# A change to a kernel

A Trainium2 kernel in raw Bass. Each change is traced through the code before it is run; then its result is given, and at the end why.

## The inputs

From the reference program:

~~~python
D_MODEL = 1024
BATCH = 1
SEQ = 1024
DEPTH = 2
GRID_W = 64
CTX_LEN = 256
HEAD_DIM = 64
ROPE_THETA = 10000.0
EPS = 1e-6
ATTN_SCALE = HEAD_DIM ** -0.5
Q_BLOCK = 128
ATT_WIDTH = D_MODEL // 2
ATT_HEADS = ATT_WIDTH // HEAD_DIM
ATT_KV_HEADS = ATT_HEADS // 4
ATT_GROUP = ATT_HEADS // ATT_KV_HEADS
ATT_KV_WIDTH = ATT_KV_HEADS * HEAD_DIM
POOL_WINDOWS = (2, 4, 8, 16)
POOL_WIDTH = D_MODEL // 4
POOL_GROUP_DIM = POOL_WIDTH // len(POOL_WINDOWS)
NA_WIDTH = D_MODEL // 4
NA_HEADS = NA_WIDTH // HEAD_DIM
NA_KH_MAX = 8
NA_KW = 16
MIX_WIDTH = ATT_WIDTH + POOL_WIDTH + NA_WIDTH
IN_SPLITS = (ATT_WIDTH, ATT_KV_WIDTH, ATT_KV_WIDTH, ATT_WIDTH,
             POOL_WIDTH, POOL_WIDTH,
             NA_WIDTH, NA_WIDTH, NA_WIDTH, NA_WIDTH)
IN_OFFSETS = tuple(int(o) for o in np.cumsum((0,) + IN_SPLITS))
IN_WIDTH = IN_OFFSETS[-1]
SPLIT_POINTS = IN_OFFSETS[1:-1]
DEPTH_2 = 1
CHUNK = 64
PLE_DIM = 256
FOX_HEADS = 8
FOX_HEAD_DIM = 64
RWKV_HEADS = 8
DECAY_LORA = 64
def setup_inputs(seed=0):
    out = dict(first_inputs(seed))
    for name, value in second_inputs(seed + 1).items():
        if name != "x":
            out[name + "_2"] = value
    return out
def setup_inputs(seed=0):
    import zlib
    import numpy as np
    out = dict(_drawn_inputs(seed))
    spreads = {}
    factors = {'att_q_gain': 8.0,
     'att_k_gain': 8.0,
     'pool_scale': 3.705,
     'na_q_gain': 8.0,
     'na_k_gain': 8.0,
     'na_rpb': 8.0,
     'k_k_2': 3.84,
     'gn_g_2': 4.255,
     'gn_b_2': 22.029,
     'g_ple_2': 200.0,
     'g_ffn_2': 3.304,
     'conv_b_2': 3.218,
     'p_2': 8.0,
     'w_ple_gate_2': 8.0,
     'w_ple_up_2': 8.0}
    for name, (base, spread) in spreads.items():
        noise = np.random.default_rng([zlib.crc32(name.encode()), seed]).standard_normal(out[name].shape)
        drawn = base * np.exp(spread * noise) if base else spread * noise
        out[name] = __import__('jax').numpy.asarray(drawn.astype(out[name].dtype))
    for name, factor in factors.items():
        out[name] = (out[name] * factor).astype(out[name].dtype)
    return out
~~~

## The kernel

This version passes the check below. Parts that the changes do not touch are left out, as marked.

~~~python
from contextlib import ExitStack
import concourse.bass as bass
import numpy as np
from concourse import mybir
ACT = mybir.ActivationFunctionType
ALU = mybir.AluOpType
AX_X = mybir.AxisListType.X
F32 = mybir.dt.float32
F32R = mybir.dt.float32r
P = 128
D = 1024
KD = D // P
# ... lines 13 to 24 left out
NORM_TILES = 8
# ... lines 26 to 28 left out
CHUNK = 64
# ... lines 30 to 40 left out
def constants():
# ... lines 42 to 80 left out
    spread = np.zeros((2 * NORM_TILES, NORM_TILES, P), np.float32)
    for tile in range(NORM_TILES):
        for h in range(2):
            pick[h * HD:(h + 1) * HD, tile, 2 * tile + h] = 1.0 / HD
            spread[2 * tile + h, tile, h * HD:(h + 1) * HD] = 1.0
    running = np.ones((P, SEQ), np.float32)
    running[:, ::CHUNK] = 0.0
    return {
        "c_minus_row": minus_row, "c_running": running, "c_pick": pick, "c_spread": spread,
# ... lines 90 to 96 left out
        self.eng, self.sem, self.n = eng, sem, 0
# ... lines 98 to 101 left out
class Program:
    def __init__(self, nc, ins, out, stack):
        self.nc, self.ins, self.out, self.stack = nc, ins, out, stack
        self.acc = stack.enter_context(nc.psum_tensor("acc", [P, 2, 3 * BANK], F32))
        self.aux = stack.enter_context(nc.psum_tensor("aux", [P, 2, BANK], F32))
        self.names = 0
        self.semaphores = []
    def sbuf(self, st, name, shape, dtype=F32, side="left"):
        self.names += 1
        return st.enter_context(self.nc.sbuf_tensor(f"{name}_{self.names}", shape, dtype, side=side))
# ... lines 112 to 115 left out
    def pair(self, st, name, shape, side="left"):
        return (self.sbuf(st, name + "_hi", shape, F32R, side), self.sbuf(st, name + "_lo", shape, F32R, side))
    def sem(self, name):
        self.names += 1
        self.semaphores.append(self.nc.alloc_semaphore(f"{name}_{self.names}"))
        return self.semaphores[-1]
# ... lines 122 to 141 left out
    def __init__(self, pg, st, nk, ahead=None):
# ... lines 143 to 155 left out
    def __init__(self, pg, st, nk, tiles, raw=None, side="left", extra=(), parts=None):
        self.pg, self.tiles, self.extra = pg, tiles, extra
# ... lines 158 to 241 left out
def multiply(pg, pe, w, rhs, acc, chunks, nk, acc_ready, acc_free, n, turns=1, maker=None, beside=None):
# ... lines 243 to 304 left out
def gemm_store(pg, w_of, n, rhs, z, chunks, nk=KD, func=None, loads=()):
# ... lines 306 to 335 left out
def gemm_residual(pg, cn, w_of, n, rhs, x, parts, nk, store=None, squares=None, maker_in=None, beside_in=None, x_source=None, ahead=None, following=None, late=False):
# ... lines 337 to 339 left out
    with ExitStack() as st:
# ... lines 341 to 348 left out
        mean_ready, rms_ready, inverted = pg.sem("mean_ready"), pg.sem("rms_ready"), pg.sem("inverted")
# ... lines 350 to 352 left out
        with nc.Block() as block:
# ... lines 354 to 399 left out
            def _(dve):
# ... lines 401 to 431 left out
                elif squares:
# ... lines 433 to 436 left out
                    nc.vector.reciprocal(pg.rstd[:, 0:width // P], pg.rstd[:, 0:width // P]).then_inc(inverted, 1)
                    dve.wait_ge(inverted, 1)
            @block.scalar
            def _(act):
# ... lines 441 to 445 left out
                for t in range(n_here if store is not None or squares else 0):
# ... lines 447 to 453 left out
                    if beside and t >= 2:
                        beside.keep(act, t - 2)
# ... lines 456 to 466 left out
class Norm:
    def __init__(self, pg, cn, x, h, gain, u, rstd_all):
        self.pg, self.cn, self.x, self.h, self.gain, self.u, self.rstd_all = pg, cn, x, h, gain, u, rstd_all
        self.spread = pg.sem("x_spread")
# ... lines 471 to 481 left out
    def tensor(self, pe):
        nc, pg = self.pg.nc, self.pg
        for c in range(2):
# ... lines 485 to 487 left out
            mm.then_inc(self.spread, 1)
    def scalar(self, act):
        nc, pg = self.pg.nc, self.pg
        hi, lo = self.h
        for c in range(2):
            act.wait_ge(self.spread, c + 1)
# ... lines 494 to 516 left out
def part_tiles(pg, tiles, dst, loads=()):
# ... lines 518 to 539 left out
def head_norm(pg, cn, jobs, width, rope):
# ... lines 541 to 544 left out
    with ExitStack() as st:
        sq = pg.sbuf(st, "squares", [P, 2, width])
        pick = pg.sbuf(st, "pick", [P, NORM_TILES, 2 * NORM_TILES])
        spread = pg.sbuf(st, "spread", [2 * NORM_TILES, NORM_TILES, P])
        rstd = pg.sbuf(st, "rstd", [heads, width])
        if rope:
            turned, level = pg.sbuf(st, "turned", [P, SEQ]), pg.sbuf(st, "level", [P, SEQ])
        loaded, sq_ready, sq_used = pg.sem("operands_loaded"), pg.sem("squares_ready"), pg.sem("squares_used")
        rms_ready, inverted, spread_ready, normed = pg.sem("rms_ready"), pg.sem("inverted"), pg.sem("spread_ready"), pg.sem("normed")
        rot_ready, rot_used, level_ready, done = pg.sem("rot_ready"), pg.sem("rot_used"), pg.sem("level_ready"), pg.sem("done")
        with nc.Block() as block:
            @block.sync
            def _(sp):
                sp.dma_start(pick[:], I["c_pick"]).then_inc(loaded, 16)
                sp.dma_start(spread[:], I["c_spread"]).then_inc(loaded, 16)
# ... lines 560 to 568 left out
            def _(pe):
# ... lines 570 to 576 left out
                def spread_row(j):
                    if j == 0:
                        pe.wait_ge(inverted, 1)
                    if j >= 2:
                        pe.wait_ge(normed, j - 1)
                    for c0, cw in chunks:
                        mm = nc.tensor.matmul(pg.acc[:, j % 2, c0:c0 + cw], spread[0:heads, j, :], rstd[:, c0:c0 + cw],
# ... lines 584 to 598 left out
            def _(dve):
                dve.wait_ge(rms_ready, 1)
                nc.vector.reciprocal(rstd[:], rstd[:]).then_inc(inverted, 1)
# ... lines 602 to 606 left out
                def turn(j):
# ... lines 608 to 611 left out
                    nc.vector.tensor_tensor(turned[:], flat(pg.aux[:]), cn["sin"][:], ALU.mult).then_inc(rot_used, 1)
                    dve.wait_ge(rot_used, j + 1)
                    dve.wait_ge(level_ready, j + 1)
                    nc.vector.tensor_tensor(z[:, 0:SEQ], level[:], turned[:], ALU.add).then_inc(done, 1)
# ... lines 616 to 635 left out
def pair_attention(pg, cn, pairs, q_cols, totals, ring, first_idle, beside=None, mask=None, parts=None):
# ... lines 637 to 708 left out
    with ExitStack() as st:
# ... lines 710 to 723 left out
        out_copied, summed, inverted = pg.sem("out_copied"), pg.sem("summed"), pg.sem("inverted")
        spread, divided = pg.sem("spread"), pg.sem("divided")
# ... lines 726 to 743 left out
        with nc.Block() as block:
            @block.tensor
            def _(pe):
# ... lines 747 to 805 left out
                def values(e):
                    p, blk, i, t, q0, qn, skip, masked = exps[e]
                    pe.wait_ge(exp_done, per_exp * (e + 1))
                    if i == 0 and blk >= 2:
                        pe.wait_ge(inverted, 4 * (blk - 1))
# ... lines 811 to 814 left out
                def sums(blk):
                    first, last, p, q0, qn = blocks[blk]
                    pe.wait_ge(out_copied, blk + 1)
# ... lines 818 to 838 left out
            def _(act):
# ... lines 840 to 855 left out
                def copy_out(blk):
                    first, last, p, q0, qn = blocks[blk]
                    act.wait_ge(added, last + 1)
                    nc.scalar.copy(pairs[p].q[:, q0:q0 + qn], outs[blk % 2][:, 0:qn]).then_inc(out_copied, 1)
# ... lines 860 to 881 left out
                for b in part_last:
                    first, last, p, q0, qn = blocks[b]
                    act.wait_ge(divided, b + 1)
                    nc.scalar.copy(parts[0][:, p, q0:q0 + qn], pairs[p].q[:, q0:q0 + qn]).then_inc(part_rounded, 1)
            @block.vector
            def _(dve):
# ... lines 888 to 927 left out
                def invert(blk, piece):
# ... lines 929 to 931 left out
                    if piece == 0 and blk >= 1:
                        dve.wait_ge(divided, blk)
                    nc.vector.reciprocal(inverse[:, cols], outs[blk % 2][:, cols]).then_inc(inverted, 1)
                    if piece == 3:
                        dve.wait_ge(inverted, 4 * blk + 4)
                        out = pairs[p].q[:, q0:q0 + qn]
                        nc.vector.tensor_tensor(out, out, inverse[:, 0:qn], ALU.mult).then_inc(divided, 1)
# ... lines 939 to 950 left out
                dve.wait_ge(divided, len(blocks))
# ... lines 952 to 958 left out
            def _(pool):
# ... lines 960 to 965 left out
                for e in sorted(pool_adds):
# ... lines 967 to 984 left out
                    for b in part_after.get(e, ()):
                        first, last, p, q0, qn = blocks[b]
                        out, hi, lo = (ap[:, q0:q0 + qn] for ap in (pairs[p].q, parts[0][:, p], parts[1][:, p]))
                        pool.wait_ge(divided, b + 1)
# ... lines 989 to 993 left out
def attention_operands(pg, cn, l, mix, na, v_tok, k_twice, k_rest, table, inner, gates_in):
# ... lines 995 to 998 left out
    groups = []
    for t0 in range(0, n_tiles, 4):
        m = min(4, n_tiles - t0)
        groups.append(([mix[:, 5, t * P:(t + 1) * P] for t in range(t0, t0 + m)], v_tok[:, t0:t0 + m, :]))
    for j in range(2):
        for t0 in range(0, n_tiles, 4):
            m = min(4, n_tiles - t0)
            cols = na[:, 4 + j, t0 * P:(t0 + m) * P]
            groups.append(([na[:, 4 + j, t * P:(t + 1) * P] for t in range(t0, t0 + m)], cols.rearrange("p (a n) -> p a n", n=P)))
    with ExitStack() as st:
# ... lines 1009 to 1013 left out
        turned, copied, rounded, rest_cleared = pg.sem("turned"), pg.sem("turn_copied"), pg.sem("keys_rounded"), pg.sem("rest_cleared")
# ... lines 1015 to 1018 left out
        with nc.Block() as block:
# ... lines 1020 to 1029 left out
            def _(pe):
                def turn(g):
                    tiles, dst = groups[g]
# ... lines 1033 to 1036 left out
                    mm.then_inc(turned, 1)
# ... lines 1038 to 1045 left out
                turn(0)
                turn(1)
                keep_busy(pg, pg.acc[:, 0], 16)
                pe.wait_ge(masks_loaded, 32)
                flip_head(0)
                flip_head(1)
                for g in range(2, len(groups)):
                    turn(g)
                    if g in (3, 5):
                        flip_head(g // 2 + 1)
                for i in range(2 if gates else 0):
                    gates.product(pe, i)
                    gates.turn(pe, i)
            @block.gpsimd
            def _(pool):
                for h in range(NA_HEADS):
                    nc.gpsimd.memset(diag[:, h], 0.0).then_inc(cleared, 1)
                for h in range(NA_HEADS):
                    pool.wait_ge(filled, h + 1)
                    if h:
                        pool.wait_ge(inner_made, 4 * h)
                    nc.gpsimd.tensor_copy(inner[:, h], table[:, h, 3:13]).then_inc(inner_made, 1)
                    pool.wait_ge(inner_made, 4 * h + 1)
                    nc.gpsimd.memset(inner[0:64, h, 8:10], -NEG).then_inc(inner_made, 1)
                    nc.gpsimd.memset(inner[64:P, h, 0:1], -NEG).then_inc(inner_made, 1)
                    nc.gpsimd.memset(inner[64:P, h, 9:10], -NEG).then_inc(inner_made, 1)
                pool.wait_ge(inner_made, 4 * NA_HEADS)
            @block.scalar
            def _(act):
                for i in range(2):
                    for half in range(2):
                        h = 2 * i + half
                        act.wait_ge(cleared, h + 1)
                        act.dma_start(diag[64:P, h, 1:16, :], diagonals(h)).then_inc(placed[h], 16)
                        nc.scalar.copy(k_twice[half * HD:(half + 1) * HD, i, :], k[i * HD:(i + 1) * HD]).then_inc(rounded, 1)
                for g, (tiles, dst) in enumerate(groups):
                    act.wait_ge(turned, g + 1)
                    nc.scalar.copy(dst, pg.aux[:, g % 2, 0:len(tiles) * P].rearrange("p (a n) -> p a n", n=P)).then_inc(copied, 1)
                for i in range(2 if gates else 0):
                    gates.keep(act, i)
                act.wait_ge(rounded, 4)
                act.wait_ge(copied, len(groups))
            @block.vector
            def _(dve):
                across = lambda m: m[:].unsqueeze(1).to_broadcast([P, NA_SLOTS, GRID_W])
                nc.vector.memset(full(k_rest[HD:HD + 1]), 1.0).then_inc(rest_cleared, 1)
                dve.wait_ge(masks_loaded, 32)
                nc.vector.tensor_scalar(fill[:], mask[:], 1.0, -NEG, ALU.add, ALU.mult).then_inc(own, 1)
                for i in range(2):
                    dve.wait_ge(rounded, 2 * i + 2)
                    nc.vector.tensor_tensor(k_rest[0:HD, i, :], k[i * HD:(i + 1) * HD], full(k_twice[i * HD:(i + 1) * HD, i, :]),
                                            ALU.subtract).then_inc(rest_parted, 1)
                dve.wait_ge(own, 1)
                for h in range(NA_HEADS):
                    dve.wait_ge(flipped, h + 1)
                    nc.vector.tensor_tensor(table[:, h], pg.acc[:, h % 2, 0:n].rearrange("p (a n) -> p a n", n=GRID_W),
                                            across(mask), ALU.mult).then_inc(masked, 1)
                    dve.wait_ge(masked, h + 1)
                    nc.vector.tensor_tensor(table[:, h], table[:, h], across(fill), ALU.add).then_inc(filled, 1)
                for i in range(2 if gates else 0):
                    gates.add(dve, i)
                if gates:
                    dve.wait_ge(gates.added, 2)
                dve.wait_ge(filled, NA_HEADS)
                dve.wait_ge(rest_parted, 2)
                dve.wait_ge(rest_cleared, 1)
def neighbour_attention(pg, cn, units, v_of, pooling_in, ahead):
    nc = pg.nc
    n = len(units)
    rows = (slice(0, HD), slice(HD, P))
    groups, by_dve, by_act, before = [], [], [], [0]
    for i, (p, qb, pieces, bias, tiles) in enumerate(units):
        for first in (0, 4):
            for hh in range(2):
                if first < len(tiles):
                    groups.append((i, hh, first, min(4, len(tiles) - first)))
                    (by_act if first else by_dve).append(len(groups) - 1)
        before.append(len(groups))
    width = [sum(cw for c0, cw, k0 in u[2]) for u in units]
    local_before = [sum(len(u[2]) > 1 for u in units[:i]) for i in range(n)]
# ... lines 1126 to 1137 stand in the diff
        ahead.begin()
        n_mixed = len(pooling.chunks)
        by_dve += [len(groups) + m for m in range(n_mixed)]
        def wait_copied(eng, count):
            eng.wait_ge(dve_copied, sum(g < count for g in by_dve))
            if any(g < count for g in by_act):
                eng.wait_ge(act_copied, sum(g < count for g in by_act))
        with nc.Block() as block:
            @block.sync
            def _(sp):
                pooling.sync(sp)
                ahead.fetch(sp)
            @block.tensor
            def _(pe):
                def scores(i):
                    q, k, pieces, bias, tiles = units[i]
                    if i == 1:
                        keep_busy(pg, banks[0], 8)
                    if i >= 1:
                        pe.wait_ge(exp_done, 2 * i)
                    for j, (c0, cw, k0) in enumerate(pieces):
                        for hh in range(2):
                            mm = nc.tensor.matmul(pg.acc[:, hh, c0:c0 + cw], q[rows[hh]], k[rows[hh], k0:k0 + cw], start=True, stop=True)
                            if j == max(0, len(pieces) - 2):
                                mm.then_inc(ctx_scored, 1)
                            elif j == len(pieces) - 1:
                                mm.then_inc(scored, 1)
                def turn(i):
                    for t in range(before[i], before[i + 1]):
                        _, hh, first, m = groups[t]
                        pe.wait_ge(exp_done, 2 * i + hh + 1)
                        if t >= 3:
                            wait_copied(pe, t - 2)
                        for j in range(m):
                            mm = nc.tensor.transpose(banks[t % 3][:, j * P:(j + 1) * P], probs[:, i % 2, hh, (first + j) * P:(first + j + 1) * P],
                                                     cn["ident"][:])
                        mm.then_inc(turned, 1)
                def values(i):
                    tiles = units[i][4]
                    wait_copied(pe, before[i + 1])
                    pe.wait_ge(inverted, 2 * i + 2)
                    if i >= 1:
                        pe.wait_ge(out_copied, i)
                    for hh in range(2):
                        nc.tensor.matmul(spread[rows[hh]], inv_sums[:, i % 2, hh:hh + 1].to_broadcast([P, HD]), cn["ident"][:], start=True, stop=True)
                    for j, t in enumerate(tiles):
                        for hh in range(2):
                            mm = nc.tensor.matmul(value[rows[hh]], v_of(i, t, hh), probs_t[:, i % 2, hh, j], start=(j == 0), stop=(j == len(tiles) - 1))
                    mm.then_inc(out_ready, 1)
                for i in range(n + 2):
                    if i < n:
                        scores(i)
                    if i >= 2:
                        values(i - 2)
                    if 1 <= i <= n:
                        turn(i - 1)
                    if i == n:
                        for m in range(n_mixed):
                            t = len(groups) + m
                            wait_copied(pe, t - 2)
                            pooling.mix(pe, m, banks[t % 3]).then_inc(turned, 1)
            @block.vector
            def _(dve):
                def invert(i, hh):
                    dve.wait_ge(exp_done, 2 * i + hh + 1)
                    if i >= 2:
                        dve.wait_ge(out_ready, i - 1)
                    nc.vector.reciprocal(inv_sums[:, i % 2, hh:hh + 1], sums[:, i % 2, hh:hh + 1]).then_inc(inverted, 1)
                def ctx_maximum(i, hh):
                    local = width[i] - CTX
                    dve.wait_ge(ctx_scored, 2 * i + hh + 1)
                    if local == 0:
                        nc.vector.tensor_reduce(neg_max[:, i % 2, hh:hh + 1], pg.acc[:, hh, 0:CTX], AX_X, ALU.min).then_inc(max_ready, 1)
                    else:
                        nc.vector.tensor_reduce(ctx_max[:, i % 2, hh:hh + 1], pg.acc[:, hh, local:width[i]], AX_X, ALU.min).then_inc(ctx_done, 1)
                def maximum(i, hh):
                    local = width[i] - CTX
                    if local:
                        dve.wait_ge(scored, 2 * local_before[i] + hh + 1)
                        dve.wait_ge(ctx_done, 2 * local_before[i] + hh + 1)
                        s = pg.acc[:, hh, 0:local]
                        nc.vector.tensor_tensor_reduce(s, s, units[i][3][hh], 1.0, ctx_max[:, i % 2, hh:hh + 1], ALU.add, ALU.min,
                                                       neg_max[:, i % 2, hh:hh + 1]).then_inc(max_ready, 1)
                def copy(t):
                    i, hh, first, m = groups[t]
                    dve.wait_ge(turned, t + 1)
# ... lines 1224 to 1232 stand in the diff
                            ctx_maximum(i, hh)
# ... lines 1234 to 1248 stand in the diff
                    act.wait_ge(max_ready, 2 * i + hh + 1)
                    if i >= 2:
                        act.wait_ge(turned, before[i - 1])
                        act.wait_ge(inverted, 2 * (i - 2) + hh + 1)
                    nc.scalar.activation(probs[:, i % 2, hh, 0:width[i]], pg.acc[:, hh, 0:width[i]], ACT.Exp,
                                         scale=-1.0, bias=neg_max[:, i % 2, hh:hh + 1], accum_out=sums[:, i % 2, hh:hh + 1]).then_inc(exp_done, 1)
                def copy(t):
                    i, hh, first, m = groups[t]
                    act.wait_ge(turned, t + 1)
                    if i >= 2:
                        act.wait_ge(out_ready, i - 1)
                    nc.scalar.copy(probs_t[:, i % 2, hh, first:first + m], banks[t % 3][:, 0:m * P].rearrange("p (a n) -> p a n", n=P)).then_inc(act_copied, 1)
                for i in range(n + 2):
                    if i < n:
                        exponential(i, 0)
# ... lines 1264 to 1271 stand in the diff
                        for t in range(before[i - 1], before[i]):
                            if t in by_act:
# ... lines 1274 to 1299 stand in the diff
        self.pg, self.cn, self.rows, self.l, self.mod, self.groups, self.slots, self.banks = pg, cn, rows, l, mod, groups, slots, banks
        self.act_c, bias, gain, self.gains = given
        self.bias, self.gain = bias[:, l], gain[:, l]
        self.loaded = [pg.sem("weights_loaded") for _ in slots]
        self.acc_ready, self.copied, self.turned, self.added = pg.sem("mod_ready"), pg.sem("row_copied"), pg.sem("rows_turned"), pg.sem("mod_added")
        self.own = pg.sem("gains_made")
    def fetch(self, queue, i):
        n = len(self.slots)
        if i >= n:
            queue.wait_ge(self.acc_ready, i - n + 1)
        first = 4 * self.groups[i]
        tiles = self.pg.ins["w_mod"][self.l, first:first + 4].rearrange("t p k n -> p t k n")
        queue.dma_start(self.slots[i % n], tiles).then_inc(self.loaded[i % n], 16)
    def product(self, pe, i):
        n = len(self.slots)
        pe.wait_ge(self.loaded[i % n], 16 * (i // n + 1))
        if i >= 2:
            pe.wait_ge(self.added, i - 1)
        for k in range(KD):
            for c in range(4):
                mm = self.pg.nc.tensor.matmul(self.banks[i % 2][32 * c:32 * c + 32, 0:P], self.act_c[:, k, :], self.slots[i % n][:, c, k, :],
                                              start=(k == 0), stop=(k == KD - 1))
        mm.then_inc(self.acc_ready, 1)
    def keep(self, act, i):
        act.wait_ge(self.acc_ready, i + 1)
        self.pg.nc.scalar.copy(self.rows[:, i, :], self.banks[i % 2][:, 0:P]).then_inc(self.copied, 1)
    def turn(self, pe, i):
        pe.wait_ge(self.copied, i + 1)
        self.pg.nc.tensor.transpose(self.banks[i % 2][:, P:2 * P], self.rows[:, i, :], self.cn["ident"][:]).then_inc(self.turned, 1)
    def add(self, dve, i):
        dve.wait_ge(self.turned, i + 1)
        first = 4 * self.groups[i]
        turned = self.banks[i % 2][:, P:2 * P].rearrange("p (c r) -> p c r", r=32)[:, :, 0:2]
        self.pg.nc.vector.tensor_tensor(self.mod[:, first:first + 4, :], turned, self.bias[:, first:first + 4].unsqueeze(2).to_broadcast([P, 4, 2]),
                                        ALU.add).then_inc(self.added, 1)
    def scales(self, dve, after):
        dve.wait_ge(self.added, after)
        step = Counter(dve, self.own)
        for s, g in enumerate(self.gains):
            step.done(self.pg.nc.vector.tensor_scalar(g[:], self.mod[:, KD:2 * KD, s], 1.0, None, ALU.add))
            step.done(self.pg.nc.vector.tensor_tensor(g[:], g[:], self.gain, ALU.mult))
def opening(pg, cn, x, scratch, mod, given, cond, weights):
    nc, I = pg.nc, pg.ins
    act_c, bias, gain, gains = given
    total, squares, _, rstd_all = scratch
    raw, w_hi, w_lo = weights
    small, cond_ready, x_loaded = pg.sem("small_loaded"), pg.sem("cond_ready"), pg.sem("ctx_loaded")
    tile_loaded = [pg.sem("x_loaded") for _ in range(KD)]
    sq_ready, sq_added = pg.sem("squares_ready"), pg.sem("squares_added")
    mean_ready, rms_ready, inverted = pg.sem("mean_ready"), pg.sem("rms_ready"), pg.sem("inverted")
    spread, kept = pg.sem("x_spread"), pg.sem("x_rstd")
    w_loaded, w_rounded, w_parted = pg.sem("first_weights_loaded"), pg.sem("weights_rounded"), pg.sem("weights_parted")
    ones = pg.ones[:].to_broadcast([P, KD * P]).rearrange("p (k n) -> p k n", n=P)
    with ExitStack() as st:
        slots = pg.sbuf(st, "weights", [P, 4, 4, KD, P])
        m = Modulation(pg, cn, pg.sbuf(st, "rows", [P, 4, P]), 0, mod, given, [2, 3, 0, 1], [slots[:, s] for s in range(4)], [pg.acc[:, b, 0:BANK] for b in range(2)])
        with nc.Block() as block:
            @block.sync
            def _(sp):
                sp.dma_start(cond[:, 0], I["c"]).then_inc(small, 16)
                sp.dma_start(cond[:, 1], I["c_ctx"]).then_inc(small, 16)
                for l in range(DEPTH):
                    sp.dma_start(bias[:, l], I["b_mod"][l]).then_inc(small, 16)
                    sp.dma_start(gain[:, l], I["norm_gain"][l]).then_inc(small, 16)
                for k in range(0, KD, 2):
                    sp.dma_start(x[:, k, 0:SEQ], I["x"][:, k]).then_inc(tile_loaded[k], 16)
                for i in (0, 2):
                    m.fetch(sp, i)
                for j in range(2):
                    sp.dma_start(raw[:, j], I["w_in"][0, j]).then_inc(w_loaded, 16)
            @block.scalar
            def _(act):
                act.dma_start(x[:, :, SEQ:TOK], I["ctx"]).then_inc(x_loaded, 16)
                for k in range(1, KD, 2):
                    act.dma_start(x[:, k, 0:SEQ], I["x"][:, k]).then_inc(tile_loaded[k], 16)
                for i in (1, 3):
                    m.fetch(act, i)
                act.wait_ge(small, 16 * (2 + 2 * DEPTH))
                nc.scalar.activation(act_c[:].rearrange("p k (r s) -> p s k r", s=2), cond[:].unsqueeze(3).to_broadcast([P, 2, KD, 16]),
                                     ACT.Silu).then_inc(cond_ready, 1)
# ... lines 1380 to 1387 left out
                for c, (c0, cw) in enumerate(BOTH):
                    act.wait_ge(spread, c + 1)
                    nc.scalar.copy(rstd_all[:, c0:c0 + cw], pg.aux[:, c % 2, 0:cw]).then_inc(kept, 1)
                for i in range(4):
                    m.keep(act, i)
# ... lines 1393 to 1402 left out
            def _(pe):
# ... lines 1404 to 1407 left out
                pe.wait_ge(inverted, 1)
                for c, (c0, cw) in enumerate(BOTH):
# ... lines 1410 to 1414 left out
                    mm.then_inc(spread, 1)
# ... lines 1416 to 1420 left out
            def _(dve):
# ... lines 1422 to 1427 left out
                nc.vector.reciprocal(pg.rstd[:], pg.rstd[:]).then_inc(inverted, 1)
# ... lines 1429 to 1434 left out
                dve.wait_ge(inverted, 1)
class Pooling:
    def __init__(self, pg, st, l, z, out, parts):
        self.pg, self.l, self.z, self.out = pg, l, z, out
# ... lines 1439 to 1451 left out
            self.plan += [("copy", tile, part) for part in range(len(parts))]
# ... lines 1453 to 1502 left out
    def keep(self, dve, m, src):
        tile, c0, cw = self.chunks[m]
        return self.pg.nc.vector.tensor_scalar(self.out[:, tile, c0:c0 + cw], src[:, 0:cw], self.scale[:, tile:tile + 1], None, ALU.mult)
def project(pg, cn, l, x, h, mix, na, pool_z, spare, square_parts, mod, gain_x, gain_c, gates_dram, weights, opened):
# ... lines 1507 to 1520 left out
    units = []
    for j in (0, 1, 2, 3, 4, 6, 7, 8, 9):
        gain = (0 if j < 4 else 1) if j < 6 else (2 if j < 8 else 3)
        units += [(tiles[j][1], c0, cw, gain, j < 5 and c0 < SEQ, chunk_at[j, c]) for c, (c0, cw) in enumerate(tiles[j][2])]
# ... lines 1525 to 1527 left out
    order += [("keep", s) for s in range(n_first)]
    order += [("split", 2), ("load", 4), ("split", 3), ("load", 5)]
    rots = [u for u, unit in enumerate(units) if unit[4]]
    for s in range(n_first, len(chunks)):
        j, c, c0, cw = chunks[s]
        at = s - n_first
        unit = at // 2 if at % 2 == 0 and at // 2 < len(units) else None
# ... lines 1535 to 1539 left out
        order.append(("keep", s))
        if unit is not None:
            order.append(("scale", unit))
            if unit + 1 < len(units):
# ... lines 1544 to 1554 left out
    with ExitStack() as st:
# ... lines 1556 to 1559 left out
        stage, _, cos, sin, rstd, turned, level, free = spare
# ... lines 1561 to 1570 left out
        inverted, normed, rot_ready = pg.sem("inverted"), pg.sem("normed"), pg.sem("rot_ready")
# ... lines 1572 to 1578 left out
        with nc.Block() as block:
            @block.sync
            def _(sp):
# ... lines 1582 to 1591 left out
                for kind, i in order:
# ... lines 1593 to 1595 left out
                    elif kind == "keep" and i in store_of:
# ... lines 1597 to 1602 left out
            def _(pool):
                if opened:
                    pool.sem_inc(parted, 2)
                for kind, i in order:
# ... lines 1607 to 1614 left out
                    elif kind == "square":
                        cw = units[i][2]
                        pool.wait_ge(sq_rounded, i + 1)
                        nc.gpsimd.tensor_tensor(sq_lo[:, 0:cw], square[:, 0:cw], full(sq_hi[:, 0:cw]), ALU.subtract).then_inc(sq_parted, 1)
                    elif kind == "rot":
                        z, c0, cw, gain, rope, s = units[i]
# ... lines 1621 to 1628 left out
            def _(pe):
# ... lines 1630 to 1646 left out
                for kind, i in order:
# ... lines 1648 to 1659 left out
                    elif kind == "mean":
                        z, c0, cw, gain, rope, s = units[i]
# ... lines 1662 to 1668 left out
                    elif kind == "rot":
                        z, c0, cw, gain, rope, s = units[i]
# ... lines 1671 to 1676 left out
            def _(act):
# ... lines 1678 to 1686 left out
                for kind, i in order:
                    if kind == "norm":
                        norm()
                    elif kind == "keep":
# ... lines 1691 to 1700 left out
                    elif kind == "square":
                        z, c0, cw, gain, rope, s = units[i]
# ... lines 1703 to 1709 left out
                    elif kind == "scale":
                        z, c0, cw, gain, rope, s = units[i]
# ... lines 1712 to 1716 left out
            def _(dve):
# ... lines 1718 to 1735 left out
                for kind, i in order:
                    if kind == "norm":
                        norm()
                    elif kind == "scale":
                        z, c0, cw, gain, rope, s = units[i]
# ... lines 1741 to 1746 left out
                        nc.vector.reciprocal(rstd[:, i % 2, 0:cw], rstd[:, i % 2, 0:cw]).then_inc(inverted, 1)
                        dve.wait_ge(inverted, i + 1)
                        stt(z[:, c0:c0 + cw], z[:, c0:c0 + cw], gains[:, gain:gain + 1], rstd[:, i % 2, 0:cw], ALU.mult, ALU.mult).then_inc(normed, 1)
                    elif kind == "rot":
                        z, c0, cw, gain, rope, s = units[i]
                        r = rots.index(i)
                        dve.wait_ge(rot_ready, r + 1)
                        nc.vector.tensor_tensor(turned, pg.aux[:, 1, 0:cw], sin[:, c0:c0 + cw], ALU.mult).then_inc(rot_used, 1)
                        dve.wait_ge(rot_used, r + 1)
                        dve.wait_ge(level_ready, r + 1)
                        nc.vector.tensor_tensor(z[:, c0:c0 + cw], level, turned, ALU.add).then_inc(turned_in, 1)
                dve.wait_ge(turned_in, len(rots))
                dve.wait_ge(normed, len(units))
class Gated:
    def __init__(self, pg, tiles, dst, gate, gates_dram, loads):
        self.pg, self.tiles, self.h, self.gates_dram, self.loads = pg, tiles, dst, gates_dram, loads
# ... lines 1763 to 1856 left out
def mixers(pg, cn, l, mix, na, pool_z, tables, gates_in, early):
# ... lines 1858 to 1875 left out
        pair_attention(pg, cn, [query_pair(p) for p in range(4)], SEQ + q_ctx * P, [by_head(5), total[:]], 4, 12 if last else 4, by_head(4))
    pg.end_section()
    ahead = Ahead(pg, early, KD, weight_tiles(pg.ins["w_out"][l]))
    units = []
    for p in range(NA_HEADS // 2):
        heads = (2 * p, 2 * p + 1)
        ctx_tiles = [SEQ // P + t for t in range(CTX // P)]
        for qb in range(SEQ // P + q_ctx):
            q, k = na[:, p, qb * P:(qb + 1) * P], na[:, 2 + p, :]
            if qb >= SEQ // P:
                units.append((q, k, [(0, CTX, SEQ)], None, ctx_tiles, p))
            elif 2 <= qb < 6:
                k0 = (qb - 2) * P
                units.append((q, k, [(BANK + P, CTX, SEQ), (BANK, P, k0 + BANK), (0, BANK, k0)],
                              [inner[:, h].rearrange("p a n -> p (a n)") for h in heads], [qb - 2 + t for t in range(5)] + ctx_tiles, p))
            else:
                k0 = 0 if qb < 2 else SEQ - BANK
                s0 = {0: 7, 1: 5, 6: 3, 7: 1}[qb]
                units.append((q, k, [(BANK, CTX, SEQ), (0, BANK, k0)], [table[:, h, s0:s0 + 8].rearrange("p a n -> p (a n)") for h in heads],
                              [k0 // P + t for t in range(4)] + ctx_tiles, p))
    neighbour_attention(pg, cn, [u[:5] for u in units],
                        lambda i, t, hh: na[:, 4 + units[i][5], t * P + hh * HD:t * P + (hh + 1) * HD],
# ... lines 1898 to 2082 left out
        pair_attention(pg, cn, [forgetting_pair(p) for p in range(FOX_TILES)], SEQ,
                       [k[:, 0, :].rearrange("p (h n) -> p h n", h=2), total[:]], 3, 24, mask=causal[:, 1, :], parts=parts)
def branches(pg, cn, x, x_store, ahead, names, cols, ops, tail, end_decay, minus_c, drams):
    nc, I = pg.nc, pg.ins
    gates_dram, qk_dram, v_dram, c_dram, bonus_dram = drams
    H = 2 * FOX_TILES
    kinds = [("value", "w_fox", 2 * FOX_TILES + j, 2 * R_TILES + j) for j in range(FOX_TILES)]
# ... lines 2090 to 2098 left out
    order = [("load", 2), ("load", 3), ("norm", 0), ("keep", 0), ("keep", 1), ("split", 2), ("load", 4)]
    order += [("keep", 2), ("keep", 3), ("split", 3), ("load", 5)]
# ... lines 2101 to 2128 left out
    for s in range(n_first, 2 * n):
# ... lines 2130 to 2136 left out
        order.append(("keep", s))
# ... lines 2138 to 2146 left out
    with ExitStack() as st:
# ... lines 2148 to 2176 left out
        turned, turn_copied, spilled = pg.sem("turned"), pg.sem("turn_copied"), pg.sem("spilled")
        sq_ready, mean_ready, rms_ready = pg.sem("squares_ready"), pg.sem("mean_ready"), pg.sem("rms_ready")
        inverted, normed = pg.sem("inverted"), pg.sem("normed")
# ... lines 2180 to 2201 left out
        with nc.Block() as block:
            @block.sync
            def _(sp):
# ... lines 2205 to 2211 left out
                for kind, i in order:
# ... lines 2213 to 2226 left out
                    elif kind == "keep" and i >= slot_of(first_gate, 0):
# ... lines 2228 to 2273 left out
            def _(pe):
# ... lines 2275 to 2300 left out
                for kind, i in order:
# ... lines 2302 to 2311 left out
                    elif kind == "turn":
# ... lines 2313 to 2318 left out
                        mm.then_inc(turned, 1)
# ... lines 2320 to 2368 left out
            def _(act):
# ... lines 2370 to 2380 left out
                for kind, i in order:
                    if kind == "norm":
                        norm()
                    elif kind == "keep":
# ... lines 2385 to 2464 left out
            def _(dve):
                step = Counter(dve, own)
                tt, stt = nc.vector.tensor_tensor, nc.vector.scalar_tensor_tensor
                def keep(i):
                    j, c = divmod(i, 2)
                    name, w, t, region = kinds[j]
                    dst = part(region, c) if name not in ("shifted", "gate") else stage[:, c]
                    if name == "shifted":
                        if shift_index(i) == 0:
                            dve.wait_ge(made, 4)
                        elif c == 0:
                            dve.wait_ge(shifted, shift_index(i))
                    elif name == "gate":
                        if j == first_gate:
                            dve.wait_ge(shifted, 2 * R_ALL)
                        else:
                            dve.wait_ge(gate_stored[c], 16 * (j - first_gate))
                    elif i == 0:
                        dve.wait_ge(x_rstd, 2)
                    dve.wait_ge(acc_ready, i + 1)
                    tt(dst, pg.acc[:, j % 2, c * BANK:(c + 1) * BANK], rstd_of[c], ALU.mult).then_inc(kept, 1)
# ... lines 2486 to 2498 left out
                for kind, i in order:
                    if kind == "norm":
                        norm()
                    elif kind == "keep":
                        keep(i)
                    elif kind == "turn":
                        j, c = divmod(i, 2)
                        dve.wait_ge(turned, i + 1)
                        nc.vector.tensor_copy(part(2 * R_TILES + j, c), extra[c]).then_inc(turn_copied, 1)
                    elif kind == "scale":
# ... lines 2509 to 2511 left out
                        nc.vector.reciprocal(rstd, rstd).then_inc(inverted, 1)
                        dve.wait_ge(inverted, i + 1)
# ... lines 2514 to 2569 left out
def rwkv_scan(pg, cn, ops, end_decay, tail):
# ... lines 2571 to 2610 left out
    with ExitStack() as st:
# ... lines 2612 to 2616 left out
        invs, turned = pg.sbuf(st, "inverse", [P, 2, pairs, 2, CHUNK]), pg.sbuf(st, "g_and_inverse_t", [P, 2, 2, H, CHUNK])
# ... lines 2618 to 2639 left out
        with nc.Block() as block:
# ... lines 2641 to 2644 left out
            def _(pe):
# ... lines 2646 to 2658 left out
                def inner(t, s):
                    c = t % 2
                    dst, out = region[c], half_banks[c]
                    level_t, inv, g_sb, inv_t = levels_t[:, c], invs[:, c], turned[:, c, 0], turned[:, c, 1]
# ... lines 2663 to 2765 left out
            def _(dve):
# ... lines 2767 to 2772 left out
                def inner(t, s):
# ... lines 2774 to 2795 left out
                    else:
                        nc.vector.tensor_copy(turned[:, c, :, pairs:, :].rearrange("p w h n -> p w (h n)"), out[:, 1]).then_inc(used_by_dve, 1)
# ... lines 2798 to 2811 left out
            def _(act):
                def inner(t, s):
# ... lines 2814 to 2826 left out
                    else:
                        nc.scalar.copy(turned[:, c, :, 0:pairs, :].rearrange("p w h n -> p w (h n)"), out[:, 0]).then_inc(used_by_act, 1)
# ... lines 2829 to 2856 left out
def rwkv_finish(pg, cn, z, cols, y, bonus_dram, parts, loads, minus_row, causal, c_parts):
# ... lines 2858 to 2860 left out
    with ExitStack() as st:
# ... lines 2862 to 2870 left out
        var_ready, std_ready, inverted, spread = pg.sem("var_ready"), pg.sem("std_ready"), pg.sem("inverted"), pg.sem("spread")
# ... lines 2872 to 2875 left out
        with nc.Block() as block:
# ... lines 2877 to 2896 left out
            def _(pe):
# ... lines 2898 to 2916 left out
                def spread_rstd(p):
# ... lines 2918 to 2923 left out
                    mm.then_inc(spread, 1)
# ... lines 2925 to 2932 left out
                pe.wait_ge(inverted, 1)
# ... lines 2934 to 2952 left out
            def _(dve):
# ... lines 2954 to 2964 left out
                nc.vector.reciprocal(rstd[:], rstd[:]).then_inc(inverted, 1)
                dve.wait_ge(centred, R_TILES)
                dve.wait_ge(bonus_loaded, 16)
                for p in range(R_TILES):
                    col = lambda name: cols[name][:, p:p + 1]
                    dve.wait_ge(spread, p + 1)
# ... lines 2971 to 2988 left out
        self.pg, self.hi, self.lo, self.sums, self.raws, self.first_made, self.n_clear = pg, hi, lo, sums, raws, first_made, n_clear
# ... lines 2990 to 3064 left out
class SevenNorm:
    def __init__(self, pg, cn, x, operands, gain, kept_sum, first_made):
        self.pg, self.cn, self.x, self.gain, self.kept_sum, self.first_made = pg, cn, x, gain, kept_sum, first_made
        self.hi, self.lo, self.whole = operands
        self.spread, self.scaled, self.rounded = pg.sem("x_spread"), pg.sem("x_scaled"), pg.sem("x_rounded")
# ... lines 3070 to 3081 left out
    def tensor(self, pe):
        nc, pg = self.pg.nc, self.pg
        for c in range(2):
# ... lines 3085 to 3087 left out
            mm.then_inc(self.spread, 1)
# ... lines 3089 to 3107 left out
    def vector(self, dve):
        nc, pg = self.pg.nc, self.pg
        dve.wait_ge(self.spread, 2)
# ... lines 3111 to 3136 left out
class SevenSums:
    def __init__(self, pg, made, banks, held):
        self.pg, self.made, self.banks = pg, made, banks
# ... lines 3140 to 3146 left out
    def keep_first(self, act, i):
# ... lines 3148 to 3150 left out
        self.pg.nc.scalar.copy(self.first, self.banks[0]).then_inc(self.first_kept, 1)
    def step(self, dve, i, o, dst):
# ... lines 3153 to 3155 left out
        bank = self.banks[o]
# ... lines 3157 to 3174 left out
def feed_forward(pg, cn, x, x_dram, g_dram, gain, buffers):
# ... lines 3176 to 3182 left out
    with ExitStack() as st:
# ... lines 3184 to 3205 left out
        banks = [pg.acc[:, b // 3, b % 3 * BANK:(b % 3 + 1) * BANK] for b in range(6)] + [pg.aux[:, 1, :]]
        first_banks = [(banks[2], banks[3]), (banks[4], banks[5])]
# ... lines 3208 to 3210 left out
        post = SevenSums(pg, w.made, banks, [held[:, a, :] for a in range(3)])
# ... lines 3212 to 3218 left out
        mean_ready, rms_ready, inverted = pg.sem("mean_ready"), pg.sem("rms_ready"), pg.sem("inverted")
# ... lines 3220 to 3225 left out
        with nc.Block() as block:
# ... lines 3227 to 3280 left out
            def _(pe):
# ... lines 3282 to 3297 left out
                for i in range(n_pairs):
                    for o in range(SEVEN):
# ... lines 3300 to 3309 left out
                        for j in range(HALF):
                            mm = three(banks[o], o, j, j == 0, j == HALF - 1)
# ... lines 3312 to 3417 left out
            def _(dve):
# ... lines 3419 to 3465 left out
                nc.vector.reciprocal(pg.rstd[:, 0:SEQ // P], pg.rstd[:, 0:SEQ // P]).then_inc(inverted, 1)
                dve.wait_ge(inverted, 1)
# ... lines 3468 to 3472 left out
    pg.c_dram = dram("forget_sums_spill", (2 * FOX_TILES, SEQ))
# ... lines 3474 to 3521 left out
        pg = Program(nc, ins, out, stack)
        cn = {"ident": pg.sbuf(stack, "ident", [P, P])}
        cn["mean"] = pg.sbuf(stack, "mean", [P, 1])
        pg.dense = pg.sbuf(stack, "dense", [P, P])
        cn["eps"] = pg.sbuf(stack, "eps", [P, 1])
        pg.ones = pg.sbuf(stack, "ones", [P, 1])
# ... lines 3528 to 3534 left out
        pg.rstd = pg.sbuf(stack, "rstd_by_token", [P, TOK // P])
# ... lines 3536 to 3563 left out
        after = lambda raw: Ahead(pg, begun, KD, weight_tiles(ins["w_fox"], 2 * FOX_TILES * P), raw, "right", [(cols["g_mix_2"][:], ins["g_mix_2"])])
# ... lines 3565 to 3621 left out
~~~

## The check

Each version is built for the chip and then run in the instruction-level simulator with its race detector on. The run must end, and the outputs must be finite and agree with the reference within bounds. A version can fail by a data race, a semaphore race, a deadlock, NaN or inf, wrong values, a read of memory that it has not written, or a refusal by the build. The simulator fills memory that was never written with NaN and refuses most reads of bytes that still belong to an earlier tile.

## Change 1, to the kernel above

~~~diff
--- before.py
+++ after.py
@@ -1126,12 +1126,12 @@
     with ExitStack() as st:
         probs = pg.sbuf(st, "probs", [P, 2, 2, BANK + P + CTX])
         probs_t = pg.sbuf(st, "probs_t", [P, 2, 2, 7, P])
-        out_parts = pg.sbuf(st, "out_and_inverse", [P, 2, 2, P])
+        inv_rows = pg.sbuf(st, "inverse_rows", [P, 2, P])
         ctx_max, neg_max, sums, inv_sums = (pg.sbuf(st, k, [P, 2, 2]) for k in ("ctx_max", "neg_max", "sums", "inv_sums"))
         banks = [pg.aux[:, 0, :]] + [pg.acc[:, b, 2 * BANK:] for b in range(2)]
         value, spread = pg.aux[:, 1, 0:P], pg.aux[:, 1, P:2 * P]
         ctx_scored, scored, max_ready, exp_done = pg.sem("ctx_scored"), pg.sem("scored"), pg.sem("max_ready"), pg.sem("exp_done")
-        inverted, divided, turned = pg.sem("inverted"), pg.sem("divided"), pg.sem("turned")
+        inverted, rows_copied, turned = pg.sem("inverted"), pg.sem("inverse_rows_copied"), pg.sem("turned")
         dve_copied, act_copied = pg.sem("copied_by_dve"), pg.sem("copied_by_act")
         out_ready, out_copied, ctx_done = pg.sem("out_ready"), pg.sem("out_copied"), pg.sem("ctx_max_done")
         pooling = pooling_in(st)
@@ -1224,9 +1224,12 @@
                     if i >= 2:
                         dve.wait_ge(out_ready, i - 1)
                     nc.vector.tensor_copy(probs_t[:, i % 2, hh, first:first + m], banks[t % 3][:, 0:m * P].rearrange("p (a n) -> p a n", n=P)).then_inc(dve_copied, 1)
-                for i in range(n + 1):
+                def divide(i):
+                    dve.wait_ge(rows_copied, i + 1)
+                    nc.vector.tensor_tensor(units[i][0], value, inv_rows[:, i % 2], ALU.mult).then_inc(out_copied, 1)
+                for i in range(n + 2):
                     for hh in range(2):
-                        if i >= 1:
+                        if 1 <= i <= n:
                             invert(i - 1, hh)
                     for hh in range(2):
                         if i < n:
@@ -1234,15 +1237,18 @@
                     for hh in range(2):
                         if i < n:
                             maximum(i, hh)
-                    if i >= 1:
+                    if 1 <= i <= n:
                         for t in range(before[i - 1], before[i]):
                             if t in by_dve:
                                 copy(t)
+                    if i >= 2:
+                        divide(i - 2)
                 for m in range(n_mixed):
                     t = len(groups) + m
                     dve.wait_ge(turned, t + 1)
                     pooling.keep(dve, m, banks[t % 3]).then_inc(dve_copied, 1)
                 dve.wait_ge(dve_copied, len(by_dve))
+                dve.wait_ge(out_copied, n)
             @block.scalar
             def _(act):
                 def exponential(i, hh):
@@ -1264,8 +1270,8 @@
                     if i >= 2:
                         act.wait_ge(out_ready, i - 1)
                         if i >= 4:
-                            act.wait_ge(divided, i - 3)
-                        nc.scalar.copy(out_parts[:, i % 2], pg.aux[:, 1, 0:2 * P].rearrange("p (a n) -> p a n", n=P)).then_inc(out_copied, 1)
+                            act.wait_ge(out_copied, i - 3)
+                        nc.scalar.copy(inv_rows[:, i % 2], spread).then_inc(rows_copied, 1)
                     if i < n:
                         exponential(i, 1)
                     if 1 <= i <= n:
@@ -1274,26 +1280,18 @@
                                 copy(t)
                     if i in (3, 4):
                         ahead.high(act, i - 3)
-                act.wait_ge(out_copied, n)
+                act.wait_ge(rows_copied, n)
                 act.wait_ge(ahead.rounded, 2)
             @block.gpsimd
             def _(pool):
                 pooling.begin(pool)
                 steps, last_step = len(pooling.plan), n - 3
-                def divide(i):
-                    pool.wait_ge(out_copied, i + 1)
-                    nc.gpsimd.tensor_tensor(units[i][0], out_parts[:, i % 2, 0], out_parts[:, i % 2, 1], ALU.mult).then_inc(divided, 1)
-                    pool.wait_ge(divided, i + 1)
                 for i in range(n):
-                    if i >= 3:
-                        divide(i - 3)
                     if i < last_step:
                         pool.wait_ge(exp_done, 2 * i + 2)
                         pooling.advance(pool, i * steps // last_step, (i + 1) * steps // last_step)
                     elif i < last_step + 2:
                         ahead.low(pool, i - last_step)
-                for i in range(n - 3, n):
-                    divide(i)
                 pool.wait_ge(ahead.parted, 2)
 class Modulation:
     def __init__(self, pg, cn, rows, l, mod, given, groups, slots, banks):
~~~

### Trace

1. The diff, hunk by hunk.
   - Allocation: `out_parts` [P, 2, 2, P] becomes `inv_rows` [P, 2, P], which is smaller. Semaphore `divided` goes and `rows_copied` comes.
   - Vector: a new `divide(i)` reads PSUM `value` (`aux[:, 1, 0:P]`) and `inv_rows`, writes `units[i][0]` and increments `out_copied`. The loop grows from `range(n + 1)` to `range(n + 2)`, with guards on `invert` and the copies, `divide(i - 2)` at the end of a trip, and a final wait on `out_copied`.
   - Scalar: the copy now takes only `spread` into `inv_rows` and increments `rows_copied`. Its slot wait changes from `divided` to `out_copied`.
   - GpSimd: `divide` and its waits go, including the last three after the loop.

2. Operand legality. `tensor_tensor(units[i][0], value, inv_rows[:, i % 2], ALU.mult)` on Vector has one PSUM input, one SBUF input and an SBUF output, each 128 columns of fp32 starting at partition 0. The Trainium skill's PSUM page allows Vector one PSUM tensor input per instruction, and this has exactly one. The operands are legal.

3. Who writes `inv_rows` before the first read? At Scalar trip i = 2, `act.wait_ge(out_ready, 1)` precedes the copy, and `i % 2` is 0. `divide(0)` waits `rows_copied >= 1` and reads slot 0. At i = 3 the copy fills slot 1 for `divide(1)`. At i = 4 slot 0 is refilled after `act.wait_ge(out_copied, 1)`, which is `divide(0)` complete. At i = n + 1 the slot is that of unit n - 1, and `out_copied >= n - 2` covers `divide(n - 3)`, its previous reader. Slot reuse is closed by that wait.

4. Can the accesses to `aux[:, 1]` collide? The tensor engine writes both `spread` and `value` in `values(i)`. Scalar reads after `out_ready`; Vector reads the same bank only after `rows_copied`, so the two readers are ordered. The next `values(i)` has `pe.wait_ge(out_copied, i)`, meaning `divide(i - 1)` is complete, and that waited for Scalar's copy of the same unit. Writer and both readers are therefore separated on every trip. No bank conflict arises here.

5. Is the output over `units[i][0]` safe against `scores(i)`, which reads it as `q`? `divide(i)` needs `out_ready` i + 1 through Scalar, which follows `turn(i)` and `exp_done` for unit i, which follow those score matmuls. That write-after-read is ordered. The counts of `out_copied` come from Vector alone, in order, so no other increment can satisfy those waits.

6. Progress on a middle trip, i = 5. Vector runs `invert(4)`, the maxima of 5, its copies of unit 4, then `divide(3)`. The last needs `rows_copied >= 4`, which Scalar produces at its trip 5 after `out_ready >= 4`, from `values(3)`. The tensor engine issues `values(3)` in its trip 5 before `turn(4)`. It needs copies of units up to 3, `inverted >= 8` and `out_copied >= 3`; Vector did all its share in trip 4. Scalar reaches its copy after `exponential(5, 0)`, whose maximum Vector issues before `divide(3)`. Steady state advances.

7. Progress at the end. The tensor loop at `i == n` runs `values(n - 2)`, `turn(n - 1)`, and then every mix:
   `for m in range(n_mixed): t = len(groups) + m; wait_copied(pe, t - 2); pooling.mix(...)`.
   Only trip n + 1 runs `values(n - 1)`. Vector at trip n does `invert(n - 1)`, its copies of unit n - 1 and `divide(n - 2)`. At trip n + 1 it does `divide(n - 1)`, and only after the loop does it reach `pooling.keep(dve, 0, ...)`. The question is whether any mix needs a `keep` that now stands behind `divide(n - 1)`.

8. The counts of `wait_copied`. `by_dve` holds the `first == 0` groups and then `len(groups) + m`. With G = `len(groups)`:
   - m = 0 asks for entries below G - 2.
   - m = 1 asks for entries below G - 1.
   - m = 2 asks for entries below G, which is every group but no mix.
   - m = 3 asks for entries below G + 1, which includes entry G, the `keep` of mix 0.
   
   For the unit list without context queries, n = 16, four groups each, G = 64 and 32 Vector groups: mix 3 waits `dve_copied >= 33`. If `q_ctx` is 2, n = 20, G = 72 and 40 Vector groups: it waits for 41. Either way the last increment must come from `keep(0)`.

9. Is `n_mixed` at least 4? The lines that build `pooling.chunks` are left out. The printed ones bound it: `keep` writes `self.out[:, tile, c0:c0 + cw]` from `src[:, 0:cw]`, where `src` is one of `banks`. One bank holds 512 fp32 by the Trainium skill's PSUM page, so `cw <= 512`. `POOL_WIDTH` is 1024 // 4 = 256, two tiles of 128 partitions, and `SEQ` is 1024. Covering 256 × 1024 outputs with chunks of at most 128 × 512 takes at least 4 chunks. So m = 3 exists.

10. Following the cycle. Mix 3 on the tensor engine waits for `keep(0)`. Vector cannot issue `keep(0)` until `divide(n - 1)` passes `dve.wait_ge(rows_copied, n)`. The nth `rows_copied` is Scalar's copy at trip n + 1, behind `act.wait_ge(out_ready, n)`. The nth `out_ready` is on `values(n - 1)`, which stands after mix 3 in the tensor stream. Each waits for the next. Could another engine supply an increment? `dve_copied`, `rows_copied` and `out_ready` each have one producer in the printed code, so none can.

11. Did the earlier code escape it? Its Vector loop had no divide: after trip n it went straight to the `keep` loop, while GpSimd did the divisions on its own stream. The dependency from `keep` on `values(n - 1)` is new, created by `divide(n - 1)` preceding the `keep` loop.

12. GpSimd after the removal. `pooling.advance` retains `exp_done`, and the final `ahead.parted` wait is unchanged. The removed waits protected `out_parts` and the division order, both now elsewhere.

13. Weighing. Operands, slots and bank ordering all close. The cycle of step 10 is fixed by program order, so it occurs on every schedule and in the first call of this block. The forecast is a hang: the tensor engine at its fourth mix, Vector at its last divide and Scalar at its last row copy.

Verdict before the run: it deadlocks (chance of passing: 3 in 100).

### Result

The version deadlocked.

~~~text
DeadlockException: Deadlock detected!
simulate(): machine quiescent with 12 timeline(s) still parked — deadlock:
  Core 0: DVE waits for ACT, ACT waits for PE, PE waits for DVE.
  The program has branches, so an instruction said to be still to come may never run.
  Core 0: DVE is stuck at I-7570 (TensorTensor, kernel.py:1229): inverse_rows_copied_190 (Sem105) is 19 and must be >= 20. ACT I-7892 (TensorCopy, kernel.py:1274) would add 1, but comes 1 instruction after I-7891, where ACT is stuck.
  Core 0: ACT is stuck at I-7891 (EventSemaphore, just before kernel.py:1274): out_ready_194 (Sem109) is 19 and must be >= 20. PE I-7120 (Matmult, kernel.py:1185) would add 1, but comes 13 instructions after I-7103, where PE is stuck.
  Core 0: PE is stuck at I-7103 (EventSemaphore, just before kernel.py:1
~~~

## Trying a fix

Step 10 found this cycle. DVE is in `divide(19)` (`rows_copied` 19, needs 20), ACT waits for `out_ready` 20, and PE waits for DVE before `values(19)`; its detail is cut. With n = 20, the `keep` loop must precede only the last divide.

~~~diff
--- before.py
+++ after.py
@@ -1228,5 +1228,5 @@
                     dve.wait_ge(rows_copied, i + 1)
                     nc.vector.tensor_tensor(units[i][0], value, inv_rows[:, i % 2], ALU.mult).then_inc(out_copied, 1)
-                for i in range(n + 2):
+                for i in range(n + 1):
                     for hh in range(2):
                         if 1 <= i <= n:
@@ -1248,4 +1248,5 @@
                     dve.wait_ge(turned, t + 1)
                     pooling.keep(dve, m, banks[t % 3]).then_inc(dve_copied, 1)
+                divide(n - 1)
                 dve.wait_ge(dve_copied, len(by_dve))
                 dve.wait_ge(out_copied, n)
~~~

Every `keep` now precedes `divide(n - 1)`, so mix 3 gets its count, PE reaches `values(n - 1)`, and ACT can supply the last `rows_copied`. `divide(n - 2)` still runs in trip n, which gives `values(n - 1)` its `out_copied` of n - 1. Counts, slots and space stay the same. The remaining risk is an ordering in the left-out pooling or ahead code that formerly rested on the GpSimd divisions; it appears small. Chance of passing: 91 in 100.

The patched version passed the check.

The run confirms that the patched order ends with matching outputs; the patched version was not run on a chip. It cures the fault and keeps every divide on Vector. "the `keep` loop must precede only the last divide" is stricter than the waits shown: mix m needs only the keeps up to that of mix m - 3, so the keeps of the last three mixes could also follow the last divide. The patch puts the last divide behind all the keeps.

## Why change 1 failed

The deciding rule is program order in the code: a wait cannot be met by an instruction that stands behind it through other engines' streams. The Trainium skill's overview gives each engine its own instruction stream, synchronized only by semaphores, and its hang guide names unsatisfiable waits as a cause, so a chip would hang too (not run). GpSimd's separate stream kept the last division out of Vector's order before the change.

The trace in hindsight. The forecast was right, and steps 7 to 10 decided it. Step 8 gave both n = 16 and n = 20; the result settles n = 20, 72 groups and a wait for 41. Step 9 inferred at least four mixes from the bank size and pool width, because the lines building `pooling.chunks` are left out; the message and the pass of the patched version fit that. Steps 3 to 6 closed slot reuse and steady progress; counts that reached 19 agree with the progress part, and the pass agrees with both.

To carry over. When work moves from one engine into another engine's stream, check whether anything after it on that engine feeds a queue that must advance before the moved work's own input is produced. Follow the middle trips and also the last ones, with the code after the loop, using real counts.
